# Transformer block: stick-breaking attention, pooling and gating branches, squared-ReLU feed-forward

A Trainium2 kernel in Tile, and a series of changes to it. Each change is traced through the code, then its result is given.

Weights arrive by DMA as 1024-column `raw` chunks, and `split_chunk` turns each into a high and a low float32r tile, so that `mm3` forms a product from three matmuls. `attention` walks 16 units of head pair and token tile, and between their stages `fill` advances the generator chain `work`, which projects later pairs and computes the other branches. `pe` ties every matmul and transpose to the one before it, so TensorE follows the program order. On chip, tiles live in tagged rings: 18 `main`, 16 `out`, 12 `tmp` and 4 `a` slots in SBUF, and 3 `mm`, 2 `z`, 2 `tr` and 1 `av` banks in PSUM. Tile derives the semaphores and gives each tile its slot at its first write; the output projection, the norms and the feed-forward part follow in the same rings.

## The reference

~~~python
import jax, jax.numpy as jnp
from jax import lax
import numpy as np
D_MODEL = 1024
BATCH = 1
SEQ = 512
DEPTH = 1
SB_HEADS = 8
SB_HEAD_DIM = 64
SB_WIDTH = SB_HEADS * SB_HEAD_DIM
SB_BLOCK = 128
POOL_WINDOWS = (2, 4, 8, 16)
POOL_GROUPS = 4
POOL_GROUP_DIM = 64
POOL_WIDTH = POOL_GROUPS * POOL_GROUP_DIM
GM_GROUPS = 4
GM_GROUP_DIM = 64
GM_WIDTH = GM_GROUPS * GM_GROUP_DIM
GM_CHUNK = 128
N_BRANCH = 3
D_FF = 4 * D_MODEL
RMS_EPS = 1e-6
IN_SIZES = (SB_WIDTH, SB_WIDTH, SB_WIDTH, POOL_WIDTH, GM_WIDTH, GM_WIDTH, N_BRANCH * D_MODEL)
D_IN = sum(IN_SIZES)
IN_SPLITS = tuple(int(s) for s in np.cumsum(IN_SIZES)[:-1])
kernel_name = "hybrid_stickbreak_pool_gmlp_block"
def rms_norm(x, gain):
    xf = x.astype(jnp.float32)
    y = xf * lax.rsqrt(jnp.mean(xf * xf, axis=-1, keepdims=True) + RMS_EPS)
    return (y * gain.astype(jnp.float32)).astype(x.dtype)
def stick_breaking_attention(q, k, v):
    B, S, H, Dh = q.shape
    scale = Dh ** -0.5
    outs = []
    for blk in range(S // SB_BLOCK):
        q0 = blk * SB_BLOCK
        q1 = q0 + SB_BLOCK
        qb = q[:, q0:q1]
        kb = k[:, :q1]
        vb = v[:, :q1]
        z = jnp.einsum('bthd,bshd->bhts', qb, kb).astype(jnp.float32) * scale
        t_idx = q0 + jnp.arange(SB_BLOCK)[:, None]
        s_idx = jnp.arange(q1)[None, :]
        strict = s_idx < t_idx
        log_not = jnp.where(strict, jax.nn.log_sigmoid(-z), 0.0)
        suffix = lax.cumsum(log_not, axis=3, reverse=True) - log_not
        a = jnp.where(strict, jnp.exp(jax.nn.log_sigmoid(z) + suffix), 0.0).astype(v.dtype)
        outs.append(jnp.einsum('bhts,bshd->bthd', a, vb))
    return jnp.concatenate(outs, axis=1)
def multiscale_pool(p, w_pool, pool_scale):
    B, S, _ = p.shape
    pg = p.reshape(B, S, POOL_GROUPS, POOL_GROUP_DIM)
    csum = jnp.cumsum(pg.astype(jnp.float32), axis=1)
    pos = jnp.arange(S, dtype=jnp.float32)
    pooled = []
    for g, w in enumerate(POOL_WINDOWS):
        cg = csum[:, :, g]
        shifted = jnp.pad(cg, ((0, 0), (w, 0), (0, 0)))[:, :S]
        count = jnp.minimum(pos + 1.0, float(w))[None, :, None]
        pooled.append((cg - shifted) / count - pg[:, :, g].astype(jnp.float32))
    pooled = jnp.stack(pooled, axis=2).astype(p.dtype)
    mixed = jnp.einsum('bsgc,gcd->bsgd', pooled, w_pool)
    return mixed.reshape(B, S, POOL_WIDTH) * pool_scale
def chunked_spatial_gating(u, v, gm_gain, w_spatial, b_spatial):
    B, S, _ = u.shape
    u = jax.nn.gelu(u)
    v = rms_norm(jax.nn.gelu(v), gm_gain)
    n_chunks = S // GM_CHUNK
    vc = v.reshape(B, n_chunks, GM_CHUNK, GM_GROUPS, GM_GROUP_DIM)
    causal = jnp.tril(jnp.ones((GM_CHUNK, GM_CHUNK), dtype=bool))
    ws = jnp.where(causal[None], w_spatial, 0.0).astype(v.dtype)
    mixed = jnp.einsum('gtp,bnpgc->bntgc', ws, vc) + b_spatial.T[:, :, None]
    return u * mixed.reshape(B, S, GM_WIDTH)
def setup_inputs(seed: int = 0) -> dict:
    key = jax.random.key(seed)
    ks = jax.random.split(key, 18)
    def nrm(k, shape, scale):
        return jax.random.normal(k, shape, jnp.float32) * scale
    def gain(k, shape):
        return 1.0 + 0.05 * jax.random.normal(k, shape, jnp.float32)
    return {
        "x": nrm(ks[0], (BATCH, SEQ, D_MODEL), 1.0),
        "w_in": nrm(ks[1], (DEPTH, D_MODEL, D_IN), D_MODEL ** -0.5),
        "w_pool": nrm(ks[2], (DEPTH, POOL_GROUPS, POOL_GROUP_DIM, POOL_GROUP_DIM), POOL_GROUP_DIM ** -0.5),
        "pool_scale": gain(ks[3], (DEPTH, POOL_WIDTH)),
        "gm_gain": gain(ks[4], (DEPTH, GM_WIDTH)),
        "w_spatial": nrm(ks[5], (DEPTH, GM_GROUPS, GM_CHUNK, GM_CHUNK), GM_CHUNK ** -0.5),
        "b_spatial": gain(ks[6], (DEPTH, GM_GROUPS, GM_CHUNK)),
        "w_br_sb": nrm(ks[7], (DEPTH, SB_WIDTH, D_MODEL), SB_WIDTH ** -0.5),
        "w_br_pool": nrm(ks[8], (DEPTH, POOL_WIDTH, D_MODEL), POOL_WIDTH ** -0.5),
        "w_br_gm": nrm(ks[9], (DEPTH, GM_WIDTH, D_MODEL), GM_WIDTH ** -0.5),
        "w_out": nrm(ks[10], (DEPTH, D_MODEL, D_MODEL), D_MODEL ** -0.5),
        "g_mix_pre": gain(ks[11], (DEPTH, D_MODEL)),
        "g_mix_post": gain(ks[12], (DEPTH, D_MODEL)),
        "g_ff_pre": gain(ks[13], (DEPTH, D_MODEL)),
        "g_ff_post": gain(ks[14], (DEPTH, D_MODEL)),
        "w_ff_in": nrm(ks[15], (DEPTH, D_MODEL, D_FF), D_MODEL ** -0.5),
        "w_ff_out": nrm(ks[16], (DEPTH, D_FF, D_MODEL), D_FF ** -0.5),
    }
def reference(x, w_in, w_pool, pool_scale, gm_gain, w_spatial, b_spatial, w_br_sb, w_br_pool,
              w_br_gm, w_out, g_mix_pre, g_mix_post, g_ff_pre, g_ff_post, w_ff_in, w_ff_out):
    B, S, D = x.shape
    for l in range(DEPTH):
        h = rms_norm(x, g_mix_pre[l])
        proj = h @ w_in[l]
        q, k, v, p_in, gm_u, gm_v, gate_in = jnp.split(proj, IN_SPLITS, axis=-1)
        o_sb = stick_breaking_attention(q.reshape(B, S, SB_HEADS, SB_HEAD_DIM),
                                        k.reshape(B, S, SB_HEADS, SB_HEAD_DIM),
                                        v.reshape(B, S, SB_HEADS, SB_HEAD_DIM)).reshape(B, S, SB_WIDTH)
        o_pool = multiscale_pool(p_in, w_pool[l], pool_scale[l])
        o_gm = chunked_spatial_gating(gm_u, gm_v, gm_gain[l], w_spatial[l], b_spatial[l])
        gates = jax.nn.sigmoid(gate_in.reshape(B, S, N_BRANCH, D))
        merged = (gates[:, :, 0] * (o_sb @ w_br_sb[l])
                  + gates[:, :, 1] * (o_pool @ w_br_pool[l])
                  + gates[:, :, 2] * (o_gm @ w_br_gm[l]))
        x = x + rms_norm(merged @ w_out[l], g_mix_post[l])
        h = rms_norm(x, g_ff_pre[l])
        ff = jnp.square(jax.nn.relu(h @ w_ff_in[l])) @ w_ff_out[l]
        x = x + rms_norm(ff, g_ff_post[l])
    return x
_drawn_inputs = setup_inputs
def setup_inputs(seed=0):
    import zlib
    import numpy as np
    out = dict(_drawn_inputs(seed))
    spreads = {}
    factors = {'gm_gain': 4.758, 'b_spatial': 3.078}
    for name, (base, spread) in spreads.items():
        noise = np.random.default_rng([zlib.crc32(name.encode()), seed]).standard_normal(out[name].shape)
        drawn = base * np.exp(spread * noise) if base else spread * noise
        out[name] = __import__('jax').numpy.asarray(drawn.astype(out[name].dtype))
    for name, factor in factors.items():
        out[name] = (out[name] * factor).astype(out[name].dtype)
    return out
~~~

## The kernel

This version passes the check below.

~~~python
from contextlib import ExitStack
from itertools import chain
import concourse.bass as bass
import concourse.tile as tile
from concourse import mybir
from concourse._compat import with_exitstack
from concourse.masks import make_identity
F32 = mybir.dt.float32
F32R = mybir.dt.float32r
BF16 = mybir.dt.bfloat16
I32 = mybir.dt.int32
AF = mybir.ActivationFunctionType
ALU = mybir.AluOpType
PSUM = bass.MemoryType.PSUM
P = 128
T = 512
D = 1024
NT = T // P
KD = D // P
HEADS = 8
DH = 64
FF = 4096
EPS = 1e-6
GELU_C = 0.044715
GELU_S = 1.5957691216057308
C_Q, C_K, C_V, C_P, C_U, C_GV, C_G = 0, 512, 1024, 1536, 1792, 2048, 2304
CHUNK = 1024
AHEAD = 3
ORDERED = True
NO_SYNC = mybir.DependencyInfo(mybir.DependencyClass.NoSync, mybir.DependencyReason.DATA)
RAW, HL = 3, 6
FILLS = (2, 1, 2, 6)
WARM = 13
V_ORDER = [("x", 0), ("w",), (0, 0), ("x", 1), ("w",), (0, 1), (1, 0), (1, 1), ("w",), (0, 2), (1, 2),
           ("x", 2), (2, 0), (2, 1), (2, 2), ("w",), (0, 3), (1, 3), (2, 3), ("x", 3), (3, 0), (3, 1),
           (3, 2), (3, 3)]
@with_exitstack
def trunk_layer(ctx: ExitStack, tc: tile.TileContext, x, w_in, w_pool, pool_scale, gm_gain,
                w_spatial, b_spatial, w_br_sb, w_br_pool, w_br_gm, w_out, g_mix_pre,
                g_mix_post, g_ff_pre, g_ff_post, w_ff_in, w_ff_out, out):
    nc = tc.nc
    x2 = x[0]
    o2 = out[0]
    cst = ctx.enter_context(tc.tile_pool(name="cst", bufs=1))
    wp = ctx.enter_context(tc.tile_pool(name="wp", bufs=1))
    sb = ctx.enter_context(tc.tile_pool(name="sb", bufs=1))
    sm = ctx.enter_context(tc.tile_pool(name="sm", bufs=4))
    RINGS = {"main": 18, "out": 16, "tmp": 12, "nb": 2, "be": 2, "a": 4}
    def slot(ring, name, dt=F32):
        return sb.tile([P, T], dt, name=name, tag=ring, bufs=RINGS[ring])
    last = []
    def pe(op, *args, **kw):
        i = op(*args, **kw).ins
        if ORDERED and last:
            tc.add_manual_dep(i, last[0].name, NO_SYNC, reason="order of the program")
        last[:] = [i]
    w_in_k = w_in[0].rearrange("(k p) n -> p k n", p=P)
    w_out_k = w_out[0].rearrange("(k p) n -> p k n", p=P)
    ff_in_k = w_ff_in[0].rearrange("(k p) n -> p k n", p=P)
    ff_out_k = w_ff_out[0].rearrange("(k p) n -> p k n", p=P)
    br_sb_k = w_br_sb[0].rearrange("(k p) n -> p k n", p=P)
    br_pool_k = w_br_pool[0].rearrange("(k p) n -> p k n", p=P)
    br_gm_k = w_br_gm[0].rearrange("(k p) n -> p k n", p=P)
    plan = []
    def plan_cols(w, c0, n=256):
        first = len(plan)
        for k in range(0, w.shape[1], CHUNK // n):
            plan.append([w[:, k:k + CHUNK // n, c0:c0 + n]])
        return range(first, len(plan))
    use = {}
    use["v"] = plan_cols(w_in_k, C_V, 512)
    def plan_qk(hp):
        for n, w0 in (("q", C_Q), ("k", C_K)):
            plan.append([w_in_k[:, :, w0 + hp * P:w0 + hp * P + P]])
            use[n, hp] = range(len(plan) - 1, len(plan))
    plan_qk(0)
    plan_qk(1)
    use["u"] = plan_cols(w_in_k, C_U)
    plan_qk(2)
    use["gv"] = plan_cols(w_in_k, C_GV)
    plan_qk(3)
    use["p"] = plan_cols(w_in_k, C_P)
    PARTS = 2
    def plan_part(dd):
        for b in (1, 2):
            use["g", b, dd] = plan_cols(w_in_k, C_G + b * D + dd * 256)
        use["br", dd] = range(len(plan), len(plan) + 1)
        plan.append([br_pool_k[:, :, dd * 256:dd * 256 + 256],
                     br_gm_k[:, :, dd * 256:dd * 256 + 256]])
    for dd in range(PARTS):
        plan_part(dd)
    for dd in range(KD // 2):
        if dd >= PARTS:
            plan_part(dd)
        use["g", 0, dd] = plan_cols(w_in_k, C_G + dd * 256)
        use["sb", dd] = range(len(plan), len(plan) + 1)
        plan.append([br_sb_k[:, :, dd * 256:dd * 256 + 256]])
    for hf in range(2):
        use["wo", hf] = plan_cols(w_out_k, hf * 512, 512)
    NB = 4
    FT = FF // P // NB
    for b in range(NB):
        for f in range(0, FT, 2):
            use["f1", b, f] = plan_cols(ff_in_k, (b * FT + f) * P)
        for hf in range(2):
            use["f2", b, hf] = plan_cols(ff_out_k[:, b * FT:(b + 1) * FT, :], hf * 512, 512)
    loaded, made = [], []
    def load_chunk():
        raw = wp.tile([P, CHUNK], F32, name="raw", bufs=RAW)
        at = 0
        for v in plan[len(loaded)]:
            _, a, b = v.shape
            nc.sync.dma_start(raw[:, at:at + a * b].rearrange("p (a b) -> p a b", a=a), v)
            at += a * b
        loaded.append(raw)
    def split_chunk():
        raw = loaded[len(made)]
        hi = wp.tile([P, CHUNK], F32R, name="whi", bufs=HL)
        lo = wp.tile([P, CHUNK], F32R, name="wlo", bufs=HL)
        nc.scalar.copy(hi, raw)
        nc.vector.tensor_sub(lo, raw, hi.bitcast(F32))
        at = 0
        outs = []
        for v in plan[len(made)]:
            _, a, b = v.shape
            outs.append(tuple(t[:, at:at + a * b].rearrange("p (a b) -> p a b", a=a)
                              for t in (hi, lo)))
            at += a * b
        made.append(outs)
        if len(loaded) < len(plan):
            load_chunk()
    class Weights:
        def __init__(self, key, part=0, keep=True):
            self.chunks, self.part, self.keep = use[key], part, keep
            self.tiles = [(i, k) for i in self.chunks
                          for k in range(plan[i][part].shape[1])]
        def __len__(self):
            return len(self.tiles)
        def __getitem__(self, k):
            i, j = self.tiles[k]
            live = self.chunks.start if self.keep else i
            while len(made) < min(len(plan), i + 1 + AHEAD, live + HL):
                split_chunk()
            h, l = made[i][self.part]
            return h[:, j, :], l[:, j, :]
    def split(src, hi, lo, scale=None):
        if scale is None:
            nc.scalar.copy(hi, src)
            nc.vector.tensor_sub(lo, src, hi.bitcast(F32))
        else:
            nc.scalar.activation(hi, src, AF.Copy, scale=scale)
            nc.vector.scalar_tensor_tensor(lo, src, scale, hi.bitcast(F32), ALU.mult,
                                           ALU.subtract)
    def mm3(ps, left, right, first, last):
        (lh, ll), (rh, rl) = left, right
        pe(nc.tensor.matmul, ps, lhsT=lh, rhs=rh, start=first, stop=False)
        pe(nc.tensor.matmul, ps, lhsT=lh, rhs=rl, start=False, stop=False)
        pe(nc.tensor.matmul, ps, lhsT=ll, rhs=rh, start=False, stop=last)
    def cut(pair, s):
        return pair[0][:, s], pair[1][:, s]
    def rstd(ssq, n, name):
        v = sm.tile([P, 1], F32, name=name + "v")
        nc.vector.tensor_scalar(v, ssq, 1.0 / n, EPS, ALU.mult, ALU.add)
        r = sm.tile([P, 1], F32, name=name + "r")
        nc.gpsimd.tensor_tensor(r, v, mhalf, ALU.pow)
        return r
    def rstd2(two, name):
        s = sm.tile([P, 1], F32, name=name + "s")
        nc.vector.tensor_add(s, two[:, 0:1], two[:, 1:2])
        return rstd(s, D, name)
    def square_sum(src, acc):
        nc.scalar.activation(slot("tmp", "junk"), src, AF.Square, accum_out=acc)
    def norm(xt, gain):
        two = sm.tile([P, 2], F32, name="n2")
        for g in range(2):
            square_sum(xt[g], two[:, g:g + 1])
        r = rstd2(two, "n")
        hn = []
        for g in range(2):
            hn.append(slot("tmp", "hn"))
            nc.vector.scalar_tensor_tensor(hn[g], xt[g], r, gain[g], ALU.mult, ALU.mult)
        return hn
    def transpose_to(hn, hT, t, banks):
        for g in range(2):
            pt = banks(g).rearrange("p (j t) -> p j t", j=4)
            for j in range(4):
                pe(nc.tensor.transpose, pt[:, j, :], hn[g][:, j * P:(j + 1) * P], ident)
            ks, ts_ = slice(4 * g, 4 * g + 4), slice(t * P, (t + 1) * P)
            split(pt, hT[0][:, ks, ts_], hT[1][:, ks, ts_])
    def load_x(t, ring):
        xt = [slot(ring, "xt") for _ in range(2)]
        for g in range(2):
            nc.sync.dma_start(xt[g], x2[t * P:(t + 1) * P, g * T:(g + 1) * T])
        return xt
    def bcast_row(src, tiles):
        for g, t in enumerate(tiles):
            n = t.shape[1]
            nc.sync.dma_start(
                t, src[g * n:(g + 1) * n].rearrange("(o n) -> o n", o=1).broadcast_to([P, n]))
        return tiles
    psum = ctx.enter_context(tc.tile_pool(name="psum", bufs=1, space=PSUM))
    def bank(tag, name, dt=F32):
        return psum.tile([P, T], dt, name=name, tag=tag,
                         bufs={"mm": 3, "z": 2, "tr": 2, "av": 1}[tag])
    xts = [load_x(0, "out")]
    grow = [slot("nb", "grow") for _ in range(2)]
    for g in range(2):
        nc.vector.memset(grow[g], 0.0)
        nc.sync.dma_start(grow[g][:1, :], g_mix_pre[:, g * T:(g + 1) * T])
    load_chunk()
    load_chunk()
    xts.append(load_x(1, "out"))
    load_chunk()
    xts.append(load_x(2, "out"))
    xts.append(load_x(3, "out"))
    warm = slot("a", "warm").bitcast(BF16)[:, :T]
    nc.vector.memset(warm, 0.0)
    wps = bank("av", "warm")
    for _ in range(WARM):
        pe(nc.tensor.matmul, wps, lhsT=warm[:, :P], rhs=warm, start=True, stop=True)
    ident = cst.tile([P, P], F32, name="ident")
    make_identity(nc, ident)
    mhalf = cst.tile([P, 1], F32, name="mhalf")
    nc.gpsimd.memset(mhalf, -0.5)
    ones = slot("be", "ones")[:, :P]
    nc.vector.memset(ones, 1.0)
    zeros = cst.tile([P, 1], F32, name="zeros")
    nc.gpsimd.memset(zeros, 0.0)
    def act_pair():
        return tuple(sb.tile([P, KD, T], F32R, name=f"hT{n}", tag=f"hT{n}", bufs=1)
                     for n in range(2))
    if True:
        gpre = [bank("tr", "gpre") for _ in range(2)]
        for g in range(2):
            pe(nc.tensor.matmul, gpre[g], lhsT=ones, rhs=grow[g], start=True, stop=True)
        hT = act_pair()
        def h_at(k, ts_=slice(0, T)):
            return hT[0][:, k, ts_], hT[1][:, k, ts_]
        wv = Weights("v")
        vT = [None] * NT
        psv = [None] * NT
        def v_part(t, c):
            if c == 0:
                psv[t] = bank("mm", "psv")
            for k in range(2 * c, 2 * c + 2):
                mm3(psv[t], h_at(k, slice(t * P, (t + 1) * P)), wv[k], k == 0, k == KD - 1)
            if c == len(use["v"]) - 1:
                vT[t] = [slot("main", "v", F32R).rearrange("p (h a d) -> p h a d", h=4, a=2)
                         for _ in range(2)]
                for g in range(2):
                    split(psv[t][:, g * 256:(g + 1) * 256].rearrange("p (h d) -> p h d", h=4),
                          vT[t][g][:, :, 0, :], vT[t][g][:, :, 1, :])
        def norm_tile(t):
            transpose_to(norm(xts[t], gpre), hT, t, lambda g: bank("z", "trx"))
        for step in V_ORDER:
            if step[0] == "x":
                norm_tile(step[1])
            elif step[0] == "w":
                split_chunk()
            else:
                v_part(*step)
        def proj(wk, c):
            ps = bank("mm", "psc")
            for k in range(KD):
                mm3(ps, cut(wk[k], slice(c, c + P)), h_at(k), k == 0, k == KD - 1)
                yield
            return ps
        oT = [None] * 4
        qk = [None] * 4
        HALF = (slice(0, DH), slice(DH, P))
        def qk_pair(hp):
            up, dn = HALF
            ps = yield from proj(Weights(("q", hp)), 0)
            xq = [slot("main", "xq", F32R) for _ in range(2)]
            ql = slot("tmp", "ql", F32R)
            nc.scalar.copy(xq[0], ps)
            nc.vector.tensor_sub(ql, ps, xq[0].bitcast(F32))
            nc.scalar.copy(xq[1][dn, :], ps[dn, :])
            nc.scalar.copy(xq[0][dn, :], ql[up, :])
            nc.scalar.copy(xq[1][up, :], ql[dn, :])
            ps = yield from proj(Weights(("k", hp)), 0)
            kh = [slot("main", "kh", F32R) for _ in range(2)]
            kl = slot("main", "kl", F32R)
            nc.scalar.copy(kh[0], ps)
            nc.vector.tensor_sub(kl, ps, kh[0].bitcast(F32))
            nc.scalar.copy(kh[1][up, :], ps[dn, :])
            nc.scalar.copy(kh[1][dn, :], ps[dn, :])
            nc.scalar.copy(kh[0][dn, :], ps[up, :])
            qk[hp] = xq, kh, kl
        def stick_scores(hp, i):
            xq, kh, kl = qk[hp]
            n = (i + 1) * P
            tsl = slice(i * P, n)
            zs = [bank("z", "z") for _ in range(2)]
            for j in range(2):
                pe(nc.tensor.matmul, zs[j][:, :n], lhsT=xq[j][:, tsl], rhs=kh[j][:, :n], start=True,
                                 stop=False)
            for j in range(2):
                pe(nc.tensor.matmul, zs[j][:, :n], lhsT=xq[j][HALF[j], tsl], rhs=kl[HALF[j], :n],
                                 start=False, stop=True)
            res = []
            for j in range(2):
                nb, be = slot("nb", "nb"), slot("be", "be")
                nc.scalar.activation(nb[:, :n], zs[j][:, :n], AF.Sigmoid, scale=-0.125)
                nc.scalar.activation(be[:, :n], zs[j][:, :n], AF.Sigmoid, scale=0.125)
                for tile_, fill in ((nb, 1.0), (be, 0.0)):
                    nc.gpsimd.affine_select(tile_[:, n - P:n], tile_[:, n - P:n], [[-1, P]],
                                            ALU.is_ge, fill, base=-1, channel_multiplier=1)
                nc.vector.tensor_tensor_scan(nb[:, :n][:, ::-1], nb[:, :n][:, ::-1],
                                             zeros.broadcast_to([P, n]), 1.0, ALU.mult, ALU.add)
                nc.vector.tensor_mul(be[:, :n - 1], be[:, :n - 1], nb[:, 1:n])
                res.append(be)
            return res
        def stick_transpose(i, be):
            pt = bank("tr", "pt").rearrange("p (s t) -> p s t", s=NT)
            for s in range(i + 1):
                pe(nc.tensor.transpose, pt[:, s, :], be[:, s * P:(s + 1) * P], ident)
            parts = []
            for s0 in range(0, i + 1, 2):
                s1 = min(s0 + 2, i + 1)
                a = slot("a", "a", F32R).rearrange("p (s a t) -> p s a t", s=2, a=2)
                split(pt[:, s0:s1, :], a[:, :s1 - s0, 0, :], a[:, :s1 - s0, 1, :])
                parts.append(a)
            return parts
        def stick_values(hp, i, parts, of):
            av = bank("av", "av").rearrange("p (j a t) -> p j a t", j=2, a=2)
            for j in range(2):
                hd = 2 * hp + j
                for s in range(i + 1):
                    vv = vT[s][hd // 4][:, hd % 4, :, :].rearrange("p a d -> p (a d)")
                    pe(nc.tensor.matmul, av[:, j, :, :], lhsT=vv, rhs=parts[j][s // 2][:, s % 2, :, :],
                                     start=s == 0, stop=s == i)
            low = slot("tmp", "low")[:DH, :2 * P].rearrange("p (j t) -> p j t", j=2)
            nc.scalar.copy(low, av[DH:P, :, 0, :])
            nc.vector.tensor_add(low, av[0:DH, :, 0, :], low)
            for j in range(2):
                nc.vector.tensor_add(of[HALF[j], i * P:(i + 1) * P], av[0:DH, j, 1, :],
                                     low[:, j, :])
        def attention(fill):
            units = [(hp, i) for hp in range(4) for i in range(NT)]
            be = parts = of = None
            for u in range(len(units) + 1):
                if u:
                    hp0, i0 = units[u - 1]
                    parts = []
                    for j in range(2):
                        parts.append(stick_transpose(i0, be[j]))
                        fill(FILLS[j])
                if u < len(units):
                    hp, i = units[u]
                    while qk[hp] is None:
                        fill(1)
                    be = stick_scores(hp, i)
                fill(FILLS[2])
                if u:
                    if i0 == 0:
                        of = slot("tmp", "of")
                    stick_values(hp0, i0, parts, of)
                    if i0 == NT - 1:
                        oT[hp0] = slot("out", "oh", F32R), slot("out", "ol", F32R)
                        split(of, *oT[hp0])
                fill(FILLS[3])
        wsr = slot("tmp", "wsr").rearrange("p (g t) -> p g t", g=4)
        nc.sync.dma_start(wsr, w_spatial[0].rearrange("g t p -> t g p"))
        bsp = cst.tile([P, 2, P], F32, name="bsp")
        for g in range(4):
            nc.sync.dma_start(bsp[(g % 2) * DH:(g % 2) * DH + DH, g // 2, :],
                              b_spatial[0, g:g + 1, :].broadcast_to([DH, P]))
        gmg, = bcast_row(gm_gain[0], [cst.tile([P, 256], F32, name="gmg")])
        wsp = slot("out", "wsh", F32R), slot("out", "wsl", F32R)
        def spatial_weights():
            pw = bank("tr", "pw").rearrange("p (g t) -> p g t", g=4)
            for g in range(4):
                pe(nc.tensor.transpose, pw[:, g, :], wsr[:, g, :], ident)
            wsf = slot("tmp", "wsf")
            nc.scalar.copy(wsf, pw.rearrange("p g t -> p (g t)"))
            nc.gpsimd.affine_select(wsf.rearrange("p (g t) -> p g t", g=4),
                                    wsf.rearrange("p (g t) -> p g t", g=4), [[0, 4], [1, P]],
                                    ALU.is_ge, 0.0, base=0, channel_multiplier=-1)
            split(wsf, *wsp)
        def gelu(dst, ps):
            raw, q = slot("tmp", "ge0"), slot("tmp", "ge1")
            nc.scalar.copy(raw, ps)
            nc.scalar.activation(q, raw, AF.Square, scale=GELU_C ** 0.5)
            nc.vector.scalar_tensor_tensor(q, q, 1.0, raw, ALU.add, ALU.mult)
            nc.scalar.activation(q, q, AF.Sigmoid, scale=GELU_S)
            nc.vector.tensor_mul(dst, q, raw)
        gu = [None] * 2
        gm = [None] * 2
        vn = [None] * 2
        def gating_u():
            wk = Weights("u")
            for a in range(2):
                ps = yield from proj(wk, a * P)
                gu[a] = slot("tmp", "gu")
                gelu(gu[a], ps)
        def gating_v():
            wk = Weights("gv")
            for b in range(2):
                ps = bank("mm", "psgv")
                for c in range(2):
                    t = 2 * b + c
                    for k in range(KD):
                        mm3(ps[:, c * 256:(c + 1) * 256], h_at(k, slice(t * P, (t + 1) * P)),
                            wk[k], k == 0, k == KD - 1)
                        if k % 2:
                            yield
                gv = slot("tmp", "gv")
                gelu(gv, ps)
                for c in range(2):
                    cs = slice(c * 256, (c + 1) * 256)
                    ssq = sm.tile([P, 1], F32, name="gssq")
                    nc.scalar.activation(slot("tmp", "junk")[:, :256], gv[:, cs], AF.Square,
                                         accum_out=ssq)
                    r = rstd(ssq, 256, "g")
                    nc.vector.scalar_tensor_tensor(gv[:, cs], gv[:, cs], r, gmg, ALU.mult,
                                                   ALU.mult)
                vn[b] = slot("out", "vnh", F32R), slot("out", "vnl", F32R)
                split(gv, *vn[b])
        def gating_mix():
            for a in range(2):
                og = slot("tmp", "og")
                for b in range(2):
                    ps = bank("mm", "pmix")
                    for c in range(2):
                        cs = slice(c * 256 + a * P, c * 256 + a * P + P)
                        mm3(ps[:, c * 256:(c + 1) * 256], cut(vn[b], cs),
                            cut(wsp, slice(a * 256, (a + 1) * 256)), True, True)
                    yield
                    pv = ps.rearrange("p (c g t) -> p c g t", c=2, g=2)
                    for j in range(2):
                        rs = slice(j * DH, (j + 1) * DH)
                        nc.vector.tensor_add(
                            og[rs, b * 256:(b + 1) * 256].rearrange("p (c t) -> p c t", c=2),
                            pv[rs, :, j, :], bsp[rs, a:a + 1, :].broadcast_to([DH, 2, P]))
                nc.vector.tensor_mul(og, og, gu[a])
                gm[a] = slot("out", "gmh", F32R), slot("out", "gml", F32R)
                split(og, *gm[a])
        pool = [None] * 2
        wpb = slot("a", "wpb")[:, :2 * P].rearrange("p (a d) -> p a d", a=2)
        wph = cst.tile([P, 2, P], F32R, name="wph")
        wpl = cst.tile([P, 2, P], F32R, name="wpl")
        psc = cst.tile([P, 2], F32, name="psc")
        inv = cst.tile([P, 2, 16], F32, name="inv")
        nc.gpsimd.memset(wpb, 0.0)
        for g in range(4):
            rs = slice((g % 2) * DH, (g % 2) * DH + DH)
            nc.sync.dma_start(wpb[rs, g // 2, rs], w_pool[0, g])
        nc.sync.dma_start(psc, pool_scale[0].rearrange("(a p o) -> p a o", p=P, o=1))
        def pool_constants():
            cnt_i = cst.tile([P, 16], I32, name="cnt_i")
            nc.gpsimd.iota(cnt_i, [[1, 16]], base=1, channel_multiplier=0)
            for g in range(4):
                rs = slice((g % 2) * DH, (g % 2) * DH + DH)
                nc.vector.tensor_scalar(inv[rs, g // 2, :], cnt_i[rs, :], float(2 << g), None,
                                        ALU.min)
            nc.vector.reciprocal(inv, inv)
            split(wpb, wph, wpl)
        pooled_p = [None] * 2
        def pooling():
            wk = Weights("p")
            for a in range(2):
                tok = slot("tmp", "tok")
                ps = yield from proj(wk, a * P)
                nc.scalar.copy(tok, ps)
                def shifted_add(src, step, rows):
                    dst = slot("tmp", "win")
                    nc.vector.tensor_add(dst[rows, step:], src[rows, step:], src[rows, :-step])
                    nc.vector.tensor_copy(dst[rows, :step], src[rows, :step])
                    if rows.start:
                        nc.vector.tensor_copy(dst[:rows.start, :], src[:rows.start, :])
                    return dst
                every, upper = slice(0, P), slice(DH, P)
                cur = tok
                for step, rows in (((1, every), (2, every), (4, every), (8, upper)) if a else
                                   ((1, every), (2, upper))):
                    cur = shifted_add(cur, step, rows)
                pooled = slot("tmp", "pooled")
                for j in range(2):
                    rs = slice(j * DH, (j + 1) * DH)
                    nc.vector.scalar_tensor_tensor(pooled[rs, :], cur[rs, :],
                                                   1.0 / float(2 << (2 * a + j)), tok[rs, :],
                                                   ALU.mult, ALU.subtract)
                first = sm.tile([P, 16], F32, name="first")
                nc.vector.tensor_mul(first, cur[:, :16], inv[:, a, :])
                nc.vector.tensor_sub(pooled[:, :16], first, tok[:, :16])
                pooled_p[a] = slot("tmp", "ph", F32R), slot("tmp", "pl", F32R)
                split(pooled, *pooled_p[a])
        def pool_mix():
            for a in range(2):
                mx = bank("mm", "psm")
                mm3(mx, (wph[:, a, :], wpl[:, a, :]), pooled_p[a], True, True)
                yield
                pool[a] = slot("out", "plh", F32R), slot("out", "pll", F32R)
                split(mx, *pool[a], scale=psc[:, a:a + 1])
        accs = [None] * KD
        mT = [None] * KD
        def gate(b, dd):
            wk = Weights(("g", b, dd))
            res = []
            for e in range(2):
                ps = yield from proj(wk, e * P)
                sg = slot("tmp", "sg")
                nc.scalar.activation(sg, ps, AF.Sigmoid)
                res.append(sg)
            return res
        def branch(w, e, rhs, sg):
            ps = bank("mm", "psb")
            for k in range(len(rhs)):
                mm3(ps, cut(w[k], slice(e * P, (e + 1) * P)), rhs[k], k == 0, k == len(rhs) - 1)
                yield
            nc.vector.tensor_mul(sg, ps, sg)
        def merge_two(dd):
            s1 = yield from gate(1, dd)
            if dd == 0:
                yield from pool_mix()
            s2 = yield from gate(2, dd)
            bp, bg = (Weights(("br", dd), n) for n in range(2))
            for e in range(2):
                yield from branch(bp, e, pool, s1[e])
                yield from branch(bg, e, gm, s2[e])
                nc.vector.tensor_add(s1[e], s1[e], s2[e])
                accs[2 * dd + e] = s1[e]
        def merge_attention(dd):
            s0 = yield from gate(0, dd)
            bs = Weights(("sb", dd))
            for e in range(2):
                d = 2 * dd + e
                yield from branch(bs, e, oT, s0[e])
                nc.vector.tensor_add(s0[e], accs[d], s0[e])
                mT[d] = slot("main", "mh", F32R), slot("main", "ml", F32R)
                split(s0[e], *mT[d])
        def run(work):
            for _ in work:
                pass
        work = chain(qk_pair(1), gating_u(), qk_pair(2), gating_v(), qk_pair(3), gating_mix(), pooling(),
                     *[merge_two(dd) for dd in range(PARTS)])
        def fill(n):
            for _ in range(n):
                next(work, None)
        run(qk_pair(0))
        spatial_weights()
        pool_constants()
        attention(fill)
        run(work)
        for dd in range(KD // 2):
            if dd >= PARTS:
                run(merge_two(dd))
            run(merge_attention(dd))
    x1 = [load_x(t, "out") for t in range(NT)]
    gpost = bcast_row(g_mix_post[0], [slot("nb", "gpost") for _ in range(2)])
    gfpre = bcast_row(g_ff_pre[0], [slot("be", "gfpre") for _ in range(2)])
    gfpost = bcast_row(g_ff_post[0], [slot("a", "gfpost") for _ in range(2)])
    SETS = {"mm": ("mm", "mm", "mm", "av"), "acc": ("z", "z", "tr", "tr")}
    def bank4(which, i, name):
        return bank(SETS[which][i % 4], name)
    def token_gemm(lhs, key, which, done, by_token, between=None):
        wk = Weights(key, keep=by_token)
        n = len(wk)
        ps = [None] * NT
        step = n if by_token else CHUNK // 512
        for k0 in range(0, n, step):
            for t in range(NT):
                if k0 == 0:
                    ps[t] = bank4(which, t, "acc")
                ts_ = slice(t * P, (t + 1) * P)
                for k in range(k0, k0 + step):
                    mm3(ps[t], cut(lhs[k], ts_), wk[k], k == 0, k == n - 1)
                    if between and k == n // 2 - 1:
                        between(t)
                if k0 + step == n:
                    done(t, ps[t])
    h2 = act_pair()
    def finish_token(t, two, yg):
        r = rstd2(two, "p")
        for g in range(2):
            nc.vector.scalar_tensor_tensor(x1[t][g], yg[g], r, x1[t][g], ALU.mult, ALU.add)
    ygs = [[None, None] for _ in range(NT)]
    hns = [None] * NT
    twos = [cst.tile([P, 2], F32, name=f"two{t}") for t in range(NT)]
    def out_done(hf):
        def done(t, ps):
            square_sum(ps, twos[t][:, hf:hf + 1])
            ygs[t][hf] = slot("out", "yg")
            nc.vector.tensor_mul(ygs[t][hf], ps, gpost[hf])
            if hf and t != 2:
                settle(t)
        return done
    def settle(t):
        finish_token(t, twos[t], ygs[t])
        hns[t] = norm(x1[t], gfpre)
    def turn(t):
        transpose_to(hns[t], h2, t, lambda g: bank4("acc", 2 * t + g, "trx"))
    def turn_before(t):
        if t >= 2:
            turn(t - 2)
        if t == 3:
            settle(2)
    token_gemm(mT, ("wo", 0), "acc", out_done(0), False)
    token_gemm(mT, ("wo", 1), "mm", out_done(1), True, turn_before)
    def ff_in(ps, wk, e, ts_):
        for k in range(KD):
            mm3(ps[:, ts_], cut(wk[k], slice(e * P, (e + 1) * P)),
                (h2[0][:, k, ts_], h2[1][:, k, ts_]), k == 0, k == KD - 1)
    def ff_act(ps):
        rl = slot("tmp", "rl")
        nc.scalar.activation(rl, ps, AF.Relu)
        nc.vector.tensor_mul(rl, rl, rl)
        a = slot("main", "ah", F32R), slot("main", "al", F32R)
        split(rl, *a)
        return a
    ys = [[None, None] for _ in range(NT)]
    for b in range(NB):
        aT = []
        first = 0
        if b == 0:
            first = 4
            halves = slice(0, T // 2), slice(T // 2, T)
            wks = [Weights(("f1", b, f)) for f in (0, 2)]
            pss = [bank4("mm", f, "psf") for f in range(first)]
            for f in range(first):
                ff_in(pss[f], wks[f // 2], f % 2, halves[0])
                if f % 2:
                    turn(2 + f // 2)
            for f in range(first):
                ff_in(pss[f], wks[f // 2], f % 2, halves[1])
                aT.append(ff_act(pss[f]))
        for f in range(first, FT):
            if f % 2 == 0:
                wk = Weights(("f1", b, f))
            ps = bank4("mm", f, "psf")
            ff_in(ps, wk, f % 2, slice(0, T))
            aT.append(ff_act(ps))
        def ff_done(hf, b=b):
            def done(t, ps):
                if b == 0:
                    ys[t][hf] = slot("out", "ys")
                    nc.scalar.copy(ys[t][hf], ps)
                else:
                    nc.vector.tensor_add(ys[t][hf], ps, ys[t][hf])
                if b == NB - 1:
                    square_sum(ys[t][hf], twos[t][:, hf:hf + 1])
                    nc.vector.tensor_mul(ys[t][hf], ys[t][hf], gfpost[hf])
                    if hf:
                        finish_token(t, twos[t], ys[t])
                        for g in range(2):
                            nc.sync.dma_start(o2[t * P:(t + 1) * P, g * T:(g + 1) * T], x1[t][g])
            return done
        for hf in range(2):
            token_gemm(aT, ("f2", b, hf), ("acc", "mm")[hf], ff_done(hf), b == NB - 1 and hf == 1)
_INS = ["x", "w_in", "w_pool", "pool_scale", "gm_gain", "w_spatial", "b_spatial", "w_br_sb",
        "w_br_pool", "w_br_gm", "w_out", "g_mix_pre", "g_mix_post", "g_ff_pre", "g_ff_post",
        "w_ff_in", "w_ff_out"]
_OUTS = [((1, 512, 1024), "float32")]
def kernel(**inputs):
    import numpy as _np
    import concourse.bacc as _bacc
    import concourse.tile as _tile
    from concourse import mybir as _mybir
    from concourse.bass_utils import run_bass_kernel_spmd as _run
    nc = _bacc.Bacc("TRN2", target_bir_lowering=False, num_devices=1)
    arrays, args = {}, []
    for name in _INS:
        a = _np.ascontiguousarray(inputs[name])
        arrays[f"in_{name}_dram"] = a
        args.append(nc.dram_tensor(f"in_{name}_dram", a.shape, _mybir.dt.from_np(a.dtype),
                                   kind="ExternalInput").ap())
    for i, (shape, dtype) in enumerate(_OUTS):
        dt = _mybir.dt.from_np(_np.dtype(dtype))
        args.append(nc.dram_tensor(f"out_{i}_dram", shape, dt, kind="ExternalOutput").ap())
    with _tile.TileContext(nc) as tc:
        trunk_layer(tc, *args)
    r = _run(nc, [arrays], core_ids=[0])
    return r.results[0]["out_0_dram"]
~~~

## The check

Each version is built for the chip and then run in the instruction-level simulator with its race detector on. The run must end, and the outputs must be finite and agree with the reference within bounds. A version can fail by a data race (a PSUM bank conflict among them), a semaphore race, a deadlock, NaN or inf, wrong values, a read of memory that it has not written, or a refusal by the build. The simulator fills memory that was never written with NaN and refuses most reads of bytes that still belong to an earlier tile. Tile gives a tile its slot at its first write; tiles of one tag take their slots in the order in which the code first writes them, while other ready work may be reordered; a deadlock over slots is found when the kernel is built.

## Change 1, to the kernel above

~~~diff
--- before.py
+++ after.py
@@ -30,10 +30,13 @@
 NO_SYNC = mybir.DependencyInfo(mybir.DependencyClass.NoSync, mybir.DependencyReason.DATA)
 RAW, HL = 3, 6
 FILLS = (2, 1, 2, 6)
+LEAD = 8
 WARM = 13
-V_ORDER = [("x", 0), ("w",), (0, 0), ("x", 1), ("w",), (0, 1), (1, 0), (1, 1), ("w",), (0, 2), (1, 2),
-           ("x", 2), (2, 0), (2, 1), (2, 2), ("w",), (0, 3), (1, 3), (2, 3), ("x", 3), (3, 0), (3, 1),
-           (3, 2), (3, 3)]
+V_ORDER = [("norm", 0), ("split", 1), ("turn", 0), ("split", 0), ("mm", 0, 0), ("norm", 1),
+           ("split", 1), ("mm", 0, 1), ("turn", 1), ("mm", 0, 2), ("norm", 2), ("mm", 1, 0),
+           ("mm", 1, 1), ("split", 0), ("mm", 1, 2), ("turn", 2), ("mm", 0, 3), ("mm", 1, 3),
+           ("norm", 3), ("mm", 2, 0), ("mm", 2, 1), ("turn", 3), ("mm", 2, 2), ("mm", 2, 3),
+           ("mm", 3, 0), ("mm", 3, 1), ("mm", 3, 2), ("mm", 3, 3)]
 @with_exitstack
 def trunk_layer(ctx: ExitStack, tc: tile.TileContext, x, w_in, w_pool, pool_scale, gm_gain,
                 w_spatial, b_spatial, w_br_sb, w_br_pool, w_br_gm, w_out, g_mix_pre,
@@ -113,12 +116,12 @@
             nc.sync.dma_start(raw[:, at:at + a * b].rearrange("p (a b) -> p a b", a=a), v)
             at += a * b
         loaded.append(raw)
-    def split_chunk():
+    def split_chunk(engine=nc.vector):
         raw = loaded[len(made)]
         hi = wp.tile([P, CHUNK], F32R, name="whi", bufs=HL)
         lo = wp.tile([P, CHUNK], F32R, name="wlo", bufs=HL)
         nc.scalar.copy(hi, raw)
-        nc.vector.tensor_sub(lo, raw, hi.bitcast(F32))
+        engine.tensor_sub(lo, raw, hi.bitcast(F32))
         at = 0
         outs = []
         for v in plan[len(made)]:
@@ -130,8 +133,8 @@
         if len(loaded) < len(plan):
             load_chunk()
     class Weights:
-        def __init__(self, key, part=0, keep=True):
-            self.chunks, self.part, self.keep = use[key], part, keep
+        def __init__(self, key, part=0, keep=True, ahead=AHEAD):
+            self.chunks, self.part, self.keep, self.ahead = use[key], part, keep, ahead
             self.tiles = [(i, k) for i in self.chunks
                           for k in range(plan[i][part].shape[1])]
         def __len__(self):
@@ -139,7 +142,7 @@
         def __getitem__(self, k):
             i, j = self.tiles[k]
             live = self.chunks.start if self.keep else i
-            while len(made) < min(len(plan), i + 1 + AHEAD, live + HL):
+            while len(made) < min(len(plan), i + 1 + self.ahead, live + HL):
                 split_chunk()
             h, l = made[i][self.part]
             return h[:, j, :], l[:, j, :]
@@ -226,6 +229,7 @@
     nc.vector.memset(ones, 1.0)
     zeros = cst.tile([P, 1], F32, name="zeros")
     nc.gpsimd.memset(zeros, 0.0)
+    nc.scalar.activation(sm.tile([P, 1], F32, name="table"), zeros, AF.Sigmoid)
     def act_pair():
         return tuple(sb.tile([P, KD, T], F32R, name=f"hT{n}", tag=f"hT{n}", bufs=1)
                      for n in range(2))
@@ -236,7 +240,7 @@
         hT = act_pair()
         def h_at(k, ts_=slice(0, T)):
             return hT[0][:, k, ts_], hT[1][:, k, ts_]
-        wv = Weights("v")
+        wv = Weights("v", ahead=0)
         vT = [None] * NT
         psv = [None] * NT
         def v_part(t, c):
@@ -250,15 +254,16 @@
                 for g in range(2):
                     split(psv[t][:, g * 256:(g + 1) * 256].rearrange("p (h d) -> p h d", h=4),
                           vT[t][g][:, :, 0, :], vT[t][g][:, :, 1, :])
-        def norm_tile(t):
-            transpose_to(norm(xts[t], gpre), hT, t, lambda g: bank("z", "trx"))
-        for step in V_ORDER:
-            if step[0] == "x":
-                norm_tile(step[1])
-            elif step[0] == "w":
-                split_chunk()
+        hns = {}
+        for what, *of in V_ORDER:
+            if what == "norm":
+                hns[of[0]] = norm(xts[of[0]], gpre)
+            elif what == "turn":
+                transpose_to(hns[of[0]], hT, of[0], lambda g: bank("z", "trx"))
+            elif what == "split":
+                split_chunk(nc.gpsimd if of[0] else nc.vector)
             else:
-                v_part(*step)
+                v_part(*of)
         def proj(wk, c):
             ps = bank("mm", "psc")
             for k in range(KD):
@@ -539,6 +544,7 @@
             for _ in range(n):
                 next(work, None)
         run(qk_pair(0))
+        fill(LEAD)
         spatial_weights()
         pool_constants()
         attention(fill)
~~~

The change reorders `V_ORDER` into norm, split, turn and matmul steps with some splits on GpSimd, sets `ahead=0` for `wv`, preloads Sigmoid, and runs `fill(LEAD)` before `spatial_weights`. Two things are to be checked: whether every `v_part` finds its chunk already split, and whether the `main` slots `qk_pair(3)` needs are freed by `stick_scores` matmuls that the `pe` order reaches with three `mm` banks.

The `v` weights are chunks 0 to 3, and `v_part(t, c)` reads chunk c. `V_ORDER` splits chunks 0 and 1 before `("mm", 0, 0)`, chunk 2 before `("mm", 0, 2)` and chunk 3 before `("mm", 0, 3)`. Every chunk is there, even with `ahead=0`.

`main` has 18 slots: eight for `v`, five for each of two pairs. `fill(LEAD)` takes 8 steps of `work` and each unit 11, so unit 7, the last reader of pair 1, has its scores after step 85. Four generators of 16 yields fill steps 1 to 64. `qk_pair(3)` therefore writes `xq` in step 73 and `kh` in step 81, and both need pair 1's slots.

Until then pair 3's two `psc` keep two `mm` banks. Step 81 gives the third to the first `pmix`. Its reader writes `og`, a `tmp` tile that follows `ql`, and `ql` waits for `xq[0]`. Step 82's second `pmix` finds no bank, and `pe` puts unit 7 behind it. Pair 1 never releases `main`, so the circle is closed.

Verdict: it deadlocks.

Result: the version deadlocked.

~~~text
DeadlockException: Deadlock detected!
Tile xq_1259 (needed by I-1262, InstTensorCopy from kernel.py::281) is waiting for a slot of tag 'main' of pool 'sb' (bufs=18); all of that tag's slots are held by kh_635, kh_636, kh_937, kh_938, kl_637, kl_939, v_288, v_289, v_300, v_301, v_360, v_361, v_391, v_392, xq_591, xq_592, xq_860, xq_861.
Tile pmix_1358 (needed by I-1359, InstMatmult from kernel.py::56) is waiting for a slot of tag 'mm' of pool 'psum' (bufs=3); all of that tag's slots are held by pmix_1349, psc_1213, psc_1267.
Tile whi_1651 (needed by I-1653, InstTensorCopy from kernel.py::123) is waiting for a slot of tag 'whi' (without tag= or offset=, a tile's tag is its name) of pool 'wp' (bufs=6); all of that tag's slots are held by whi_1214, whi_1268, whi_1418, whi_1475, whi_1628, whi_975.
[cut]
~~~

## Change 2, to the kernel above

~~~diff
--- before.py
+++ after.py
@@ -30,10 +30,13 @@
 NO_SYNC = mybir.DependencyInfo(mybir.DependencyClass.NoSync, mybir.DependencyReason.DATA)
 RAW, HL = 3, 6
 FILLS = (2, 1, 2, 6)
+LEAD = 8
 WARM = 13
-V_ORDER = [("x", 0), ("w",), (0, 0), ("x", 1), ("w",), (0, 1), (1, 0), (1, 1), ("w",), (0, 2), (1, 2),
-           ("x", 2), (2, 0), (2, 1), (2, 2), ("w",), (0, 3), (1, 3), (2, 3), ("x", 3), (3, 0), (3, 1),
-           (3, 2), (3, 3)]
+V_ORDER = [("norm", 0), ("split", 1), ("turn", 0), ("split", 0), ("mm", 0, 0), ("norm", 1),
+           ("split", 1), ("mm", 0, 1), ("turn", 1), ("mm", 0, 2), ("norm", 2), ("mm", 1, 0),
+           ("mm", 1, 1), ("split", 0), ("mm", 1, 2), ("turn", 2), ("mm", 0, 3), ("mm", 1, 3),
+           ("norm", 3), ("mm", 2, 0), ("mm", 2, 1), ("turn", 3), ("mm", 2, 2), ("mm", 2, 3),
+           ("mm", 3, 0), ("mm", 3, 1), ("mm", 3, 2), ("mm", 3, 3)]
 @with_exitstack
 def trunk_layer(ctx: ExitStack, tc: tile.TileContext, x, w_in, w_pool, pool_scale, gm_gain,
                 w_spatial, b_spatial, w_br_sb, w_br_pool, w_br_gm, w_out, g_mix_pre,
@@ -113,12 +116,12 @@
             nc.sync.dma_start(raw[:, at:at + a * b].rearrange("p (a b) -> p a b", a=a), v)
             at += a * b
         loaded.append(raw)
-    def split_chunk():
+    def split_chunk(engine=nc.vector):
         raw = loaded[len(made)]
         hi = wp.tile([P, CHUNK], F32R, name="whi", bufs=HL)
         lo = wp.tile([P, CHUNK], F32R, name="wlo", bufs=HL)
         nc.scalar.copy(hi, raw)
-        nc.vector.tensor_sub(lo, raw, hi.bitcast(F32))
+        engine.tensor_sub(lo, raw, hi.bitcast(F32))
         at = 0
         outs = []
         for v in plan[len(made)]:
@@ -226,6 +229,7 @@
     nc.vector.memset(ones, 1.0)
     zeros = cst.tile([P, 1], F32, name="zeros")
     nc.gpsimd.memset(zeros, 0.0)
+    nc.scalar.activation(sm.tile([P, 1], F32, name="table"), zeros, AF.Sigmoid)
     def act_pair():
         return tuple(sb.tile([P, KD, T], F32R, name=f"hT{n}", tag=f"hT{n}", bufs=1)
                      for n in range(2))
@@ -250,15 +254,16 @@
                 for g in range(2):
                     split(psv[t][:, g * 256:(g + 1) * 256].rearrange("p (h d) -> p h d", h=4),
                           vT[t][g][:, :, 0, :], vT[t][g][:, :, 1, :])
-        def norm_tile(t):
-            transpose_to(norm(xts[t], gpre), hT, t, lambda g: bank("z", "trx"))
-        for step in V_ORDER:
-            if step[0] == "x":
-                norm_tile(step[1])
-            elif step[0] == "w":
-                split_chunk()
+        hns = {}
+        for what, *of in V_ORDER:
+            if what == "norm":
+                hns[of[0]] = norm(xts[of[0]], gpre)
+            elif what == "turn":
+                transpose_to(hns[of[0]], hT, of[0], lambda g: bank("z", "trx"))
+            elif what == "split":
+                split_chunk(nc.gpsimd if of[0] else nc.vector)
             else:
-                v_part(*step)
+                v_part(*of)
         def proj(wk, c):
             ps = bank("mm", "psc")
             for k in range(KD):
@@ -368,6 +373,10 @@
                               b_spatial[0, g:g + 1, :].broadcast_to([DH, P]))
         gmg, = bcast_row(gm_gain[0], [cst.tile([P, 256], F32, name="gmg")])
         wsp = slot("out", "wsh", F32R), slot("out", "wsl", F32R)
+        def gating_consts():
+            spatial_weights()
+            pool_constants()
+            yield
         def spatial_weights():
             pw = bank("tr", "pw").rearrange("p (g t) -> p g t", g=4)
             for g in range(4):
@@ -533,14 +542,13 @@
         def run(work):
             for _ in work:
                 pass
-        work = chain(qk_pair(1), gating_u(), qk_pair(2), gating_v(), qk_pair(3), gating_mix(), pooling(),
+        work = chain(qk_pair(1), gating_u(), qk_pair(2), gating_v(), gating_consts(), qk_pair(3), gating_mix(), pooling(),
                      *[merge_two(dd) for dd in range(PARTS)])
         def fill(n):
             for _ in range(n):
                 next(work, None)
         run(qk_pair(0))
-        spatial_weights()
-        pool_constants()
+        fill(LEAD)
         attention(fill)
         run(work)
         for dd in range(KD // 2):
~~~

The change reorders `V_ORDER`, moves some splits to GpSimd, adds `fill(LEAD)`, and runs `spatial_weights` and `pool_constants` inside `work` after `gating_v`. Two things are to be checked: whether the `pe` order reaches the `stick_scores` calls that free `main` slots for `qk_pair(3)` before `mm` banks run out, and whether `wpb` releases its `a` slot when `stick_transpose` needs all four.

`qk_pair(1)`, `gating_u`, `qk_pair(2)` and `gating_v` yield 16 times each, `gating_consts` once. `qk_pair(3)` so takes steps 66 to 81 of `work`, writing `xq` in step 74 and `kh` in step 82. `fill(LEAD)` is 8 steps and a unit 11, which puts the scores of unit 7, pair 1's last reader, after step 85. Before them `v` holds eight `main` slots and pairs 1 and 2 hold ten: all 18.

Pair 3's two `psc` therefore stay in two `mm` banks, undrained. Step 82 puts the first `pmix` in the third. Its `tensor_add` writes `og`, which follows `ql` in `tmp`, and `ql` is computed from the unwritten `xq[0]`. Step 83 needs a fourth bank, and `pe` keeps unit 7 behind that matmul.

`split(wpb, wph, wpl)` needs only a memset and DMAs and writes `cst` tiles. It can run ahead of its place, so the `a` slot comes back for the four tiles of `i0 == 2`. The circle of `main` and `mm` remains: a deadlock.

Verdict: it deadlocks.

Result: the version deadlocked.

~~~text
DeadlockException: Deadlock detected!
Tile xq_1265 (needed by I-1268, InstTensorCopy from kernel.py::281) is waiting for a slot of tag 'main' of pool 'sb' (bufs=18); all of that tag's slots are held by kh_616, kh_617, kh_918, kh_919, kl_618, kl_920, v_306, v_307, v_318, v_319, v_378, v_379, v_409, v_410, xq_572, xq_573, xq_841, xq_842.
Tile whi_1651 (needed by I-1653, InstTensorCopy from kernel.py::123) is waiting for a slot of tag 'whi' (without tag= or offset=, a tile's tag is its name) of pool 'wp' (bufs=6); all of that tag's slots are held by whi_1223, whi_1274, whi_1444, whi_1475, whi_1628, whi_956.
Tile pmix_1368 (needed by I-1369, InstMatmult from kernel.py::56) is waiting for a slot of tag 'mm' of pool 'psum' (bufs=3); all of that tag's slots are held by pmix_1349, psc_1222, psc_1273.
[cut]
~~~

## Change 3, to the kernel above

~~~diff
--- before.py
+++ after.py
@@ -30,10 +30,13 @@
 NO_SYNC = mybir.DependencyInfo(mybir.DependencyClass.NoSync, mybir.DependencyReason.DATA)
 RAW, HL = 3, 6
 FILLS = (2, 1, 2, 6)
+LEAD = 8
 WARM = 13
-V_ORDER = [("x", 0), ("w",), (0, 0), ("x", 1), ("w",), (0, 1), (1, 0), (1, 1), ("w",), (0, 2), (1, 2),
-           ("x", 2), (2, 0), (2, 1), (2, 2), ("w",), (0, 3), (1, 3), (2, 3), ("x", 3), (3, 0), (3, 1),
-           (3, 2), (3, 3)]
+V_ORDER = [("norm", 0), ("split", 1), ("turn", 0), ("split", 0), ("mm", 0, 0), ("norm", 1),
+           ("split", 1), ("mm", 0, 1), ("turn", 1), ("mm", 0, 2), ("norm", 2), ("mm", 1, 0),
+           ("mm", 1, 1), ("split", 0), ("mm", 1, 2), ("turn", 2), ("mm", 0, 3), ("mm", 1, 3),
+           ("norm", 3), ("mm", 2, 0), ("mm", 2, 1), ("turn", 3), ("mm", 2, 2), ("mm", 2, 3),
+           ("mm", 3, 0), ("mm", 3, 1), ("mm", 3, 2), ("mm", 3, 3)]
 @with_exitstack
 def trunk_layer(ctx: ExitStack, tc: tile.TileContext, x, w_in, w_pool, pool_scale, gm_gain,
                 w_spatial, b_spatial, w_br_sb, w_br_pool, w_br_gm, w_out, g_mix_pre,
@@ -113,12 +116,12 @@
             nc.sync.dma_start(raw[:, at:at + a * b].rearrange("p (a b) -> p a b", a=a), v)
             at += a * b
         loaded.append(raw)
-    def split_chunk():
+    def split_chunk(engine=nc.vector):
         raw = loaded[len(made)]
         hi = wp.tile([P, CHUNK], F32R, name="whi", bufs=HL)
         lo = wp.tile([P, CHUNK], F32R, name="wlo", bufs=HL)
         nc.scalar.copy(hi, raw)
-        nc.vector.tensor_sub(lo, raw, hi.bitcast(F32))
+        engine.tensor_sub(lo, raw, hi.bitcast(F32))
         at = 0
         outs = []
         for v in plan[len(made)]:
@@ -130,8 +133,8 @@
         if len(loaded) < len(plan):
             load_chunk()
     class Weights:
-        def __init__(self, key, part=0, keep=True):
-            self.chunks, self.part, self.keep = use[key], part, keep
+        def __init__(self, key, part=0, keep=True, ahead=AHEAD):
+            self.chunks, self.part, self.keep, self.ahead = use[key], part, keep, ahead
             self.tiles = [(i, k) for i in self.chunks
                           for k in range(plan[i][part].shape[1])]
         def __len__(self):
@@ -139,7 +142,7 @@
         def __getitem__(self, k):
             i, j = self.tiles[k]
             live = self.chunks.start if self.keep else i
-            while len(made) < min(len(plan), i + 1 + AHEAD, live + HL):
+            while len(made) < min(len(plan), i + 1 + self.ahead, live + HL):
                 split_chunk()
             h, l = made[i][self.part]
             return h[:, j, :], l[:, j, :]
@@ -226,6 +229,7 @@
     nc.vector.memset(ones, 1.0)
     zeros = cst.tile([P, 1], F32, name="zeros")
     nc.gpsimd.memset(zeros, 0.0)
+    nc.scalar.activation(sm.tile([P, 1], F32, name="table"), zeros, AF.Sigmoid)
     def act_pair():
         return tuple(sb.tile([P, KD, T], F32R, name=f"hT{n}", tag=f"hT{n}", bufs=1)
                      for n in range(2))
@@ -236,7 +240,7 @@
         hT = act_pair()
         def h_at(k, ts_=slice(0, T)):
             return hT[0][:, k, ts_], hT[1][:, k, ts_]
-        wv = Weights("v")
+        wv = Weights("v", ahead=0)
         vT = [None] * NT
         psv = [None] * NT
         def v_part(t, c):
@@ -250,15 +254,16 @@
                 for g in range(2):
                     split(psv[t][:, g * 256:(g + 1) * 256].rearrange("p (h d) -> p h d", h=4),
                           vT[t][g][:, :, 0, :], vT[t][g][:, :, 1, :])
-        def norm_tile(t):
-            transpose_to(norm(xts[t], gpre), hT, t, lambda g: bank("z", "trx"))
-        for step in V_ORDER:
-            if step[0] == "x":
-                norm_tile(step[1])
-            elif step[0] == "w":
-                split_chunk()
+        hns = {}
+        for what, *of in V_ORDER:
+            if what == "norm":
+                hns[of[0]] = norm(xts[of[0]], gpre)
+            elif what == "turn":
+                transpose_to(hns[of[0]], hT, of[0], lambda g: bank("z", "trx"))
+            elif what == "split":
+                split_chunk(nc.gpsimd if of[0] else nc.vector)
             else:
-                v_part(*step)
+                v_part(*of)
         def proj(wk, c):
             ps = bank("mm", "psc")
             for k in range(KD):
@@ -368,6 +373,10 @@
                               b_spatial[0, g:g + 1, :].broadcast_to([DH, P]))
         gmg, = bcast_row(gm_gain[0], [cst.tile([P, 256], F32, name="gmg")])
         wsp = slot("out", "wsh", F32R), slot("out", "wsl", F32R)
+        def gating_consts():
+            spatial_weights()
+            pool_constants()
+            yield
         def spatial_weights():
             pw = bank("tr", "pw").rearrange("p (g t) -> p g t", g=4)
             for g in range(4):
@@ -533,14 +542,13 @@
         def run(work):
             for _ in work:
                 pass
-        work = chain(qk_pair(1), gating_u(), qk_pair(2), gating_v(), qk_pair(3), gating_mix(), pooling(),
+        work = chain(qk_pair(1), gating_u(), qk_pair(2), gating_v(), gating_consts(), qk_pair(3), gating_mix(), pooling(),
                      *[merge_two(dd) for dd in range(PARTS)])
         def fill(n):
             for _ in range(n):
                 next(work, None)
         run(qk_pair(0))
-        spatial_weights()
-        pool_constants()
+        fill(LEAD)
         attention(fill)
         run(work)
         for dd in range(KD // 2):
~~~

The change reworks `V_ORDER` with `ahead=0` for `wv`, adds `fill(LEAD)`, and defers `spatial_weights` and `pool_constants` to `gating_consts` within `work`. Two things are to be checked: whether `wsr` and `wpb`, held longer, leave enough `tmp` and `a` slots for attention, and whether `qk_pair(3)` and `gating_mix` get their `main`, `tmp` and `mm` slots without waiting on matmuls later in the `pe` order.

`wsr` keeps a `tmp` slot until its transposes in step 65 of `work`. Beside it live two `gu`, `of`, `low` and, in `gating_v`, `ge0`, `ge1`, `gv` and `junk`: nine of 12. `wpb` leaves three `a` slots, while `i0 == 2` needs four; but `split(wpb, wph, wpl)` waits for no matmul and writes `cst` tiles, so it can run early and return the slot. Both rings suffice.

`gating_consts` takes step 65, so `qk_pair(3)` writes `xq` in step 74. All 18 `main` slots are then taken: eight `v`, ten of pairs 1 and 2. Pair 1 is last read by unit 7, whose scores stand after 8 + 7 × 11 = 85 steps.

The `psc` of pair 3's q waits for `xq`, and the `psc` of its k waits for `kh`: two `mm` banks. The first `pmix`, step 82, takes the third and is drained into `og`. In `tmp`, `og` comes after `ql`, which waits for `xq[0]`. The second `pmix`, step 83, gets no bank, and in `pe` order it precedes unit 7. Nothing can free `main`.

Verdict: it deadlocks.

Result: the version deadlocked.

~~~text
DeadlockException: Deadlock detected!
Tile xq_1265 (needed by I-1268, InstTensorCopy from kernel.py::281) is waiting for a slot of tag 'main' of pool 'sb' (bufs=18); all of that tag's slots are held by kh_616, kh_617, kh_918, kh_919, kl_618, kl_920, v_288, v_289, v_300, v_301, v_360, v_361, v_391, v_392, xq_572, xq_573, xq_841, xq_842.
Tile whi_1651 (needed by I-1653, InstTensorCopy from kernel.py::123) is waiting for a slot of tag 'whi' (without tag= or offset=, a tile's tag is its name) of pool 'wp' (bufs=6); all of that tag's slots are held by whi_1223, whi_1274, whi_1444, whi_1475, whi_1628, whi_956.
Tile pmix_1368 (needed by I-1369, InstMatmult from kernel.py::56) is waiting for a slot of tag 'mm' of pool 'psum' (bufs=3); all of that tag's slots are held by pmix_1349, psc_1222, psc_1273.
[cut]
~~~

## Change 4, to the kernel above

~~~diff
--- before.py
+++ after.py
@@ -30,10 +30,13 @@
 NO_SYNC = mybir.DependencyInfo(mybir.DependencyClass.NoSync, mybir.DependencyReason.DATA)
 RAW, HL = 3, 6
 FILLS = (2, 1, 2, 6)
+LEAD = 8
 WARM = 13
-V_ORDER = [("x", 0), ("w",), (0, 0), ("x", 1), ("w",), (0, 1), (1, 0), (1, 1), ("w",), (0, 2), (1, 2),
-           ("x", 2), (2, 0), (2, 1), (2, 2), ("w",), (0, 3), (1, 3), (2, 3), ("x", 3), (3, 0), (3, 1),
-           (3, 2), (3, 3)]
+V_ORDER = [("norm", 0), ("split", 1), ("turn", 0), ("split", 0), ("mm", 0, 0), ("norm", 1),
+           ("split", 1), ("mm", 0, 1), ("turn", 1), ("mm", 0, 2), ("norm", 2), ("mm", 1, 0),
+           ("mm", 1, 1), ("split", 0), ("mm", 1, 2), ("turn", 2), ("mm", 0, 3), ("mm", 1, 3),
+           ("norm", 3), ("mm", 2, 0), ("mm", 2, 1), ("turn", 3), ("mm", 2, 2), ("mm", 2, 3),
+           ("mm", 3, 0), ("mm", 3, 1), ("mm", 3, 2), ("mm", 3, 3)]
 @with_exitstack
 def trunk_layer(ctx: ExitStack, tc: tile.TileContext, x, w_in, w_pool, pool_scale, gm_gain,
                 w_spatial, b_spatial, w_br_sb, w_br_pool, w_br_gm, w_out, g_mix_pre,
@@ -113,12 +116,12 @@
             nc.sync.dma_start(raw[:, at:at + a * b].rearrange("p (a b) -> p a b", a=a), v)
             at += a * b
         loaded.append(raw)
-    def split_chunk():
+    def split_chunk(engine=nc.vector):
         raw = loaded[len(made)]
         hi = wp.tile([P, CHUNK], F32R, name="whi", bufs=HL)
         lo = wp.tile([P, CHUNK], F32R, name="wlo", bufs=HL)
         nc.scalar.copy(hi, raw)
-        nc.vector.tensor_sub(lo, raw, hi.bitcast(F32))
+        engine.tensor_sub(lo, raw, hi.bitcast(F32))
         at = 0
         outs = []
         for v in plan[len(made)]:
@@ -130,8 +133,8 @@
         if len(loaded) < len(plan):
             load_chunk()
     class Weights:
-        def __init__(self, key, part=0, keep=True):
-            self.chunks, self.part, self.keep = use[key], part, keep
+        def __init__(self, key, part=0, keep=True, ahead=AHEAD):
+            self.chunks, self.part, self.keep, self.ahead = use[key], part, keep, ahead
             self.tiles = [(i, k) for i in self.chunks
                           for k in range(plan[i][part].shape[1])]
         def __len__(self):
@@ -139,7 +142,7 @@
         def __getitem__(self, k):
             i, j = self.tiles[k]
             live = self.chunks.start if self.keep else i
-            while len(made) < min(len(plan), i + 1 + AHEAD, live + HL):
+            while len(made) < min(len(plan), i + 1 + self.ahead, live + HL):
                 split_chunk()
             h, l = made[i][self.part]
             return h[:, j, :], l[:, j, :]
@@ -226,6 +229,7 @@
     nc.vector.memset(ones, 1.0)
     zeros = cst.tile([P, 1], F32, name="zeros")
     nc.gpsimd.memset(zeros, 0.0)
+    nc.scalar.activation(sm.tile([P, 1], F32, name="table"), zeros, AF.Sigmoid)
     def act_pair():
         return tuple(sb.tile([P, KD, T], F32R, name=f"hT{n}", tag=f"hT{n}", bufs=1)
                      for n in range(2))
@@ -250,15 +254,16 @@
                 for g in range(2):
                     split(psv[t][:, g * 256:(g + 1) * 256].rearrange("p (h d) -> p h d", h=4),
                           vT[t][g][:, :, 0, :], vT[t][g][:, :, 1, :])
-        def norm_tile(t):
-            transpose_to(norm(xts[t], gpre), hT, t, lambda g: bank("z", "trx"))
-        for step in V_ORDER:
-            if step[0] == "x":
-                norm_tile(step[1])
-            elif step[0] == "w":
-                split_chunk()
+        hns = {}
+        for what, *of in V_ORDER:
+            if what == "norm":
+                hns[of[0]] = norm(xts[of[0]], gpre)
+            elif what == "turn":
+                transpose_to(hns[of[0]], hT, of[0], lambda g: bank("z", "trx"))
+            elif what == "split":
+                split_chunk(nc.gpsimd if of[0] else nc.vector)
             else:
-                v_part(*step)
+                v_part(*of)
         def proj(wk, c):
             ps = bank("mm", "psc")
             for k in range(KD):
@@ -533,12 +538,14 @@
         def run(work):
             for _ in work:
                 pass
-        work = chain(qk_pair(1), gating_u(), qk_pair(2), gating_v(), qk_pair(3), gating_mix(), pooling(),
+        work = chain(qk_pair(1), gating_u(), qk_pair(2), gating_v(), pooling(), gating_mix(),
+                     qk_pair(3),
                      *[merge_two(dd) for dd in range(PARTS)])
         def fill(n):
             for _ in range(n):
                 next(work, None)
         run(qk_pair(0))
+        fill(LEAD)
         spatial_weights()
         pool_constants()
         attention(fill)
~~~

The change reworks `V_ORDER`, gives `Weights` an `ahead` parameter that `wv` leaves at `AHEAD`, adds `fill(LEAD)`, and places `pooling` and `gating_mix` ahead of `qk_pair(3)` in `work`. Two things are to be checked: whether pairs 2 and 3 get `main` slots without stalling the `pe` order, and whether twelve `tmp` slots suffice while `gu`, `pooled_p` and `of` are live together.

`fill(LEAD)` takes 8 steps of `work` and each unit 11, so the scores of unit u stand after step 8 + 11u: unit 3, pair 0's last, after 41, and unit 7, pair 1's last, after 85. `qk_pair(2)` spans steps 33 to 48 and writes `xq` in step 41. Its two `psc` take two of three `mm` banks, and the next matmuls in `pe` order are unit 3's, which use `z` and return five `main` slots. `pooling` takes steps 65 to 80 and `gating_mix` 81 to 84, so `qk_pair(3)` writes `xq` in step 93, behind unit 7.

In `tmp`, two `gu`, two tiles of `pooled_p[0]` and `of` stand beside `tok`, two `win` and `low`: nine. Once `pooled_p` has four, the seven held tiles need only `og` and `low` more. Twelve suffice.

`plan` still lists pair 3's chunks 14 and 15 before 16 and 17 of `p`. Six `whi` slots hold 14 to 19 during `pooling`; chunk 20 is read only in `merge_two(0)`, after `qk_pair(3)`. The constants are written before `attention(fill)`.

Verdict: it passes the check.

Result: the version passed the check.
